# A change to a kernel

A Trainium2 kernel in raw Bass. Each change is traced through the code before it is run; then its result is given, and at the end why.

## The inputs

From the reference program:

~~~python
D_MODEL = 1024
BATCH = 1
SEQ = 512
DEPTH = 1
D_MIX = D_MODEL
DIFF_WIDTH = D_MIX // 2
DIFF_HEADS = 4
DIFF_QK_DIM = 64
DIFF_V_DIM = DIFF_WIDTH // DIFF_HEADS
NSA_WIDTH = D_MIX - DIFF_WIDTH
NSA_HEADS = 8
NSA_HEAD_DIM = NSA_WIDTH // NSA_HEADS
NSA_KV_HEADS = 2
NSA_GROUP = NSA_HEADS // NSA_KV_HEADS
CMP_BLOCK = 32
CMP_STRIDE = 16
CMP_HIDDEN = 256
SEL_BLOCK = 64
SEL_TOPK = 8
N_LOCAL_BLOCKS = 2
FORCE_BONUS = 1000.0
WINDOW = 512
Q_BLOCK = 128
SEL_Q_BLOCK = 32
RMS_EPS = 1e-6
NEG_BIG = -1e30
COL_DIFF_Q = DIFF_HEADS * 2 * DIFF_QK_DIM
COL_DIFF_K = DIFF_HEADS * 2 * DIFF_QK_DIM
COL_DIFF_V = DIFF_WIDTH
COL_DIFF_Z = DIFF_WIDTH
COL_NSA_Q = NSA_WIDTH
COL_NSA_KV = 6 * NSA_KV_HEADS * NSA_HEAD_DIM
COL_NSA_Z = NSA_WIDTH
COL_NSA_GATE = 3 * NSA_HEADS
IN_COLS = COL_DIFF_Q + COL_DIFF_K + COL_DIFF_V + COL_DIFF_Z + COL_NSA_Q + COL_NSA_KV + COL_NSA_Z + COL_NSA_GATE
D_CONV = 512
CONV_K = 3
N_HEADS = 8
HEAD_DIM = 64
D_ATTN = N_HEADS * HEAD_DIM
N_IDX_HEADS = 8
def setup_inputs(seed=0):
    out = dict(first_inputs(seed))
    for name, value in second_inputs(seed + 1).items():
        if name != "x":
            out[name + "_2"] = value
    return out
def setup_inputs(seed=0):
    import zlib
    import numpy as np
    out = dict(_drawn_inputs(seed))
    spreads = {}
    factors = {'norm_g': 2.673,
     'diff_q_norm_g': 4.71,
     'diff_k_norm_g': 5.756,
     'diff_lambda_q1': 34.09,
     'diff_lambda_k2': 3.112,
     'diff_subln_g': 4.824,
     'nsa_q_norm_g': 8.0,
     'nsa_k_norm_g': 8.0,
     'cmp_pos': 3.667,
     'cmp_b1': 8.0,
     'g_mix_2': 2.696,
     'b_gate_2': 8.0,
     'g_ffn_2': 11.792,
     'g_final_2': 7.745,
     'rel_bias_2': 3.434}
    for name, (base, spread) in spreads.items():
        noise = np.random.default_rng([zlib.crc32(name.encode()), seed]).standard_normal(out[name].shape)
        drawn = base * np.exp(spread * noise) if base else spread * noise
        out[name] = __import__('jax').numpy.asarray(drawn.astype(out[name].dtype))
    for name, factor in factors.items():
        out[name] = (out[name] * factor).astype(out[name].dtype)
    return out
~~~

## The kernel

This version passes the check below. Parts that the changes do not touch are left out, as marked.

~~~python
import math
from collections import Counter
from contextlib import ExitStack
import concourse.bass as bass
import numpy as np
from concourse import mybir
P = 128
T = 512
D = 1024
NT = T // P
ND = D // P
DH = 64
# ... lines 13 to 16 left out
CMP_BLOCK, CMP_STRIDE, CMP_HIDDEN = 32, 16, 256
# ... lines 18 to 24 left out
DFF = 2816
NFF = DFF // P
# ... lines 27 to 29 left out
PIECE = 512
# ... lines 31 to 36 left out
C_CB, C_CC, C_CX, C_Q, C_K, C_V, C_IQ, C_IK, C_IW, C_GA, C_GB = (
    0, 512, 1024, 1536, 2048, 2112, 2176, 2688, 2752, 2760, 3784)
R_NORM, R_MIX, R_FFN, R_BGATE, R_CONV, R_B1, R_POS = 0, 8, 16, 24, 40, 52, 56
# ... lines 40 to 65 left out
        self.c0, self.m, self.kind, self.idx = c0, m, kind, idx
class Unit:
    def __init__(self, name, parts, nk, width, tiles, k0=0, first=True, last=True, act=False, token=False):
        self.name, self.parts, self.nk, self.width, self.tiles = name, parts, nk, width, tiles
        self.k0, self.first, self.last, self.act, self.token = k0, first, last, act, token
class Job:
    def __init__(self, which, parts, br=0, compressed=False):
        self.which, self.parts, self.br, self.compressed = which, parts, br, compressed
# ... lines 74 to 79 left out
def build(nc, a, out):
# ... lines 81 to 88 left out
    def token_units(name, w, c0, kind, half, ktiles=ND, act=False):
# ... lines 90 to 101 left out
    dq_u, dk_u, nq_u, nz_u, z_u = ([feature_unit(name, w1in, c0, kind, j) for j in range(2)] for name, c0, kind in (
        ("diff_q", C_DQ, "dq"), ("diff_k", C_DK, "dk"), ("nsa_q", C_NQ, "nq"), ("nsa_z", C_NZ, "nz"),
        ("diff_z", C_DZ, "z")))
    kv_u = Unit("cmp_kv", [(rows_of(w1in, 0, ND, C_KV, 256), 0, 256)], ND, 256,
                [Tile(0, P, "cmp", 0), Tile(P, P, "cmp", 1)])
    nk_u, nv_u = two_parts("nsa_k", 256, 512, "kd"), two_parts("nsa_v", 384, 640, "vd")
    nv_u.tiles, nv_u.token = [Tile(0, P, "vd", i) for i in range(NT)], True
# ... lines 109 to 113 left out
    out1_u = token_units("out_1", a["w_out"][0], 0, "residual", 0) + token_units("out_1", a["w_out"][0], 512, "residual", 1)
# ... lines 115 to 119 left out
    gate_u = [feature_unit("gates", w2in, C_GA, "gate", j) for j in range(8)]
    branch_u = [Unit(name, [(rows_of(w, 0, 4, 512 * half, 512), 0, 512)], 4, 512,
                     [Tile(P * j, P, name, 4 * half + j) for j in range(4)], k0=k0)
                for name, w, k0 in (("branch_a", a["w_branch_a_2"][0], 0), ("branch_b", a["w_branch_b_2"][0], 4))
                for half in range(2)]
    out2_u = (token_units("out_2", a["w_out_2"][0], 0, "residual", 0)
              + token_units("out_2", a["w_out_2"][0], 512, "residual", 1))
    FFN_STEPS = DFF // 256
    FFN_PIECES = ND * 256 // PIECE
    ffn_u = [Unit("ffn", None, ND, 256, None) for _ in range(2 * FFN_STEPS)]
    down_u = (token_units("down", a["w_ffn_down_2"][0], 0, "residual", 0, ktiles=NFF, act=True)
              + token_units("down", a["w_ffn_down_2"][0], 512, "residual", 1, ktiles=NFF, act=True))
    plan, units = [], []
    count, turn = Counter(), Counter()
    left = {b: [] for b in range(8)}
# ... lines 135 to 145 left out
        waits, left[b] = left[b], None
# ... lines 147 to 150 left out
    def tick():
# ... lines 152 to 155 left out
        for _, do in due:
            do()
    def flush():
        while pending:
# ... lines 160 to 180 stand in the diff
        t.ax = ("early", count["ax"] % 4)
        count["ax"] += 1
# ... lines 183 to 191 left out
        elif t.kind in AUX_COPY:
# ... lines 193 to 195 left out
        elif t.kind in ("cmp", "kik", "z", "nz"):
# ... lines 197 to 209 left out
        elif t.kind in ("branch_a", "branch_b"):
# ... lines 211 to 221 left out
        left[t.aux_bank] = [("aux_copied", t.copied)]
# ... lines 223 to 228 left out
        for b, _ in banks:
# ... lines 230 to 265 left out
    def project(us, banks, size, before=None):
# ... lines 267 to 279 left out
                    t.done = upto("tile_done") if end and u.last else None
# ... lines 281 to 301 left out
    h_hi_at, h_lo_at = {}, {}
# ... lines 303 to 306 left out
        h_lo_at[what, m] = ("h_lo_done", upto("h_lo_done"))
# ... lines 308 to 317 left out
            t.done = upto("tile_done")
# ... lines 319 to 342 left out
    for which in ("diff", "nsa", "dsa"):
# ... lines 344 to 352 left out
    for which in ("diff", "nsa", "dsa"):
# ... lines 354 to 365 left out
    def attend(which, n=1):
        for _ in range(n):
# ... lines 368 to 382 left out
    left[COL_BANK] = [("col_done", 1)]
    left[4], left[0] = [("rows_done", 1)], [("rows_done", 2)]
# ... lines 385 to 390 left out
        col_waits, left[COL_BANK] = left[COL_BANK], [("col_done", 2)]
# ... lines 392 to 396 left out
        t.bank, t.waits = 6, left[6] + left[7]
        left[6] = left[7] = None
        for half in range(2):
# ... lines 400 to 411 left out
        left[7] = [("kc_done", 1)]
# ... lines 413 to 420 left out
        left[6] = [("kc_squares", 2)]
        emit("values")
    def scores(b):
        waits = left[6] + left[7]
        left[6] = left[7] = [("cmp_lg_done", b + 1)]
        emit("cmp", b=b, part=0, waits=waits)
        for part in range(1, 3):
# ... lines 428 to 438 left out
    left[4], left[5], left[6] = None, None, None
    left[3] = left[7] = [("diff_evac", len(jobs["diff"]))]
    AUXB[0] = (2,)
    turn[RING2] = 0
    def ahead(which, steps, start=0):
# ... lines 444 to 466 left out
    last_of_block = count["tile_done"]
    def heads_out(h):
        t = Tile(0, P, "heads", h)
        t.bank, t.waits = take(RING2)
        t.done = upto("tile_done")
        t.ve = upto("mix_done")
        left[t.bank] = [("mix_done", t.ve)]
        emit("heads_out", t=t)
        return t
    at = 0
# ... lines 477 to 498 left out
    left[4] = left[5] = pt_at[last.t:last.t + 2]
    left[3] = left[6] = pt_at[nsa_last[2].t:nsa_last[2].t + 2]
    left[2] = left[7] = [("o_out", NSA_HEADS // 2)]
# ... lines 502 to 511 left out
    left[4] = left[5] = left[6] = left[7] = None
    at_index = [0]
    def index():
        for _ in range(2):
            if at_index[0] < 3 * DSA_HEADS // 2:
                emit("index", m=at_index[0])
                at_index[0] += 1
        if at_index[0] == 3 * DSA_HEADS // 2:
            at_index[0] += 1
            emit("select")
# ... lines 522 to 537 left out
    left[3] = left[6] = pt_at[t_n - 2:t_n]
    left[2] = left[7] = [("o_out", (NSA_HEADS + DSA_HEADS) // 2)]
    left[4] = left[5] = [("lg_done", sub_n)]
    last_gate, last_gate_evac = count["tile_done"], count["sc_evac"]
# ... lines 542 to 547 left out
    for m in range(4, ND):
# ... lines 549 to 552 left out
    transposed_norm(R_FFN, banks_after(out2_u[-1].tiles[-1].bank, RING4))
    ffn_last, turned_last[0] = turned_last[0], None
# ... lines 555 to 566 stand in the diff
    units_before_ffn = order[:ffn_u[0].n]
    merged_tiles = out2_u[0].tiles + out2_u[-1].tiles
    ctx = ExitStack()
    with ctx:
        def sb(name, shape, dt=F32):
            return ctx.enter_context(nc.sbuf_tensor(name, shape, dt))
        def sem(name):
            return ctx.enter_context(nc.semaphore(name))
# ... lines 575 to 579 left out
        raw = sb("raw", [P, 2, 2048])
        w_hi = sb("w_hi", [P, 2, 2048], F32R)
        w_lo = sb("w_lo", [P, 2, 2048], F32R)
# ... lines 583 to 589 stand in the diff
        st = sb("st", [P, 304])
# ... lines 591 to 595 left out
        vec_rows = PT[0:NROWS, 0, 0:P]
# ... lines 597 to 603 left out
        def region(start, *shape):
            n = int(np.prod(shape))
            v = pool[:, start:start + n]
            if len(shape) == 2:
                v = v.rearrange("p (a b) -> p a b", b=shape[1])
            if len(shape) == 3:
                v = v.rearrange("p (a b c) -> p a b c", b=shape[1], c=shape[2])
            return v
# ... lines 612 to 639 left out
        split_sources = dict(mix=[mix(k) for k in range(ND)],
                             branches=[ya[:, m, :] for m in range(4)] + [ot2[:, m, :] for m in range(4)],
# ... lines 642 to 647 stand in the diff
            o = {1: 0, 2: 256, 3: 640}[i]
# ... lines 649 to 652 left out
        bank = [ctx.enter_context(nc.psum_tensor(f"bank{j}", [P, T], F32)) for j in range(8)]
# ... lines 654 to 684 left out
        raw_in = [sem("raw_in0"), sem("raw_in1")]
        hi_done, lo_done, part_done, tile_done = sem("hi_done"), sem("lo_done"), sem("part_done"), sem("tile_done")
        lo_dve = sem("lo_dve")
# ... lines 688 to 698 left out
        pt_dve = sem("pt_dve")
        diff_evac, o_out, mix_done = sem("diff_evac"), sem("o_out"), sem("mix_done")
        flat_done, hid_mm, hid_done, kc_mm = sem("flat_done"), sem("hid_mm"), sem("hid_done"), sem("kc_mm")
        hid_copied, hid_turned = sem("hid_copied"), sem("hid_turned")
        kc_squares, kc_avg, kc_root, kc_done = sem("kc_squares"), sem("kc_avg"), sem("kc_root"), sem("kc_done")
        cmp_s_done, cmp_lg_done, cmp_ex_done, cmp_p_done = sem("cmp_s_done"), sem("cmp_lg_done"), sem("cmp_ex_done"), sem("cmp_p_done")
        diff_sums, diff_root, diff_recip, diff_out = sem("diff_sums"), sem("diff_root"), sem("diff_recip"), sem("diff_out")
        table_in, rows_mm = sem("table_in"), sem("rows_mm")
        rows_done, scratch_in, bias_in = sem("rows_done"), sem("scratch_in"), sem("bias_in")
# ... lines 708 to 714 stand in the diff
        bias_dram = nc.dram_tensor("bias_dram", [DSA_HEADS, BIASW], F32, kind="Internal").ap()
        by_name = dict(hi_done=hi_done, lo_done=lo_done, lo_dve=lo_dve, aux_in=aux_in, ve_evac=ve_evac, sc_evac=sc_evac, hid_done=hid_done, res_done=res_done,
                       branch_done=branch_done, aux_root=aux_root, aux_done=aux_done, aux_copied=aux_copied,
                       norm_done=norm_done, cmp_lg_done=cmp_lg_done, h_lo_done=h_lo_done,
# ... lines 719 to 725 stand in the diff
        def slot(t, n, u):
            return t[:, n % 2, 0:u.nk * u.width].rearrange("p (k c) -> p k c", c=u.width)
        def act_pieces(u):
            o = 4 * (u.act0 % 2)
            return [(o + k, u.k0 + k, 1) for k in range(u.nk)] if u.act0 == 0 else [(o, u.k0, u.nk)]
        def act_done_at(u, j):
            return j + 1 if u.act0 == 0 else down_u[0].nk + u.act0
# ... lines 733 to 749 left out
        @block.sync
# ... lines 751 to 757 stand in the diff
                    sp.dma_start(slot(raw, 0, u)[:, half:u.nk, :], src[:, half:u.nk, :]).then_inc(raw_in[0], 16)
                    return
                for src, c0, width in u.parts:
                    sp.dma_start(slot(raw, u.n, u)[:, :, c0:c0 + width], src).then_inc(raw_in[u.n % 2], 16)
            def small_loads():
                rows = [(R_MIX, a["g_mix_2"][0].rearrange("(r c) -> r c", c=P)),
                        (R_FFN, a["g_ffn_2"][0].rearrange("(r c) -> r c", c=P)),
# ... lines 765 to 776 left out
                for half in range(2):
                    cols = slice(DH * half, DH * half + DH)
# ... lines 779 to 788 left out
            for u in units_before_ffn:
                load(u)
                if u.n == 0:
                    sp.dma_start(const[:, K_ONES:K_END], a["const"][:, K_ONES:K_END]).then_inc(const_in, 16)
                    small_loads()
                if u.n == 1:
                    sp.dma_start(cmp_w2[:, :, :, :], a["cmp_w2"][0].rearrange("k (h p) d -> p k h d", p=P))\
                      .then_inc(w1_in[0], 16)
                if 1 <= u.n < 5:
                    kv, half = divmod(u.n - 1, 2)
                    w1 = a["cmp_w1"][0, kv].rearrange("(q p) n -> p q n", p=P)
# ... lines 800 to 811 stand in the diff
            for i in range(NT - 1):
                sp.wait_ge(y_act, i + 1)
                if i == NT - 2:
                    sp.wait_ge(y_done, 1)
                sp.dma_start(out[0, P * i:P * i + P, :], zs[:, i, :]).then_inc(out_done, 16)
            sp.wait_ge(y_done, 2)
            sp.dma_start(out[0, T - P:T, LAST_COLS:D], zs[:, NT - 1, LAST_COLS:D]).then_inc(out_done, 16)
            sp.wait_ge(out_done, 16 * (NT + 1))
        @block.gpsimd
        def _(pool_e):
            def split_lo(u):
                size = u.nk * u.width
                for o in range(0, size, PIECE):
# ... lines 825 to 827 left out
                    cols = slice(o, min(o + PIECE, size))
# ... lines 829 to 840 left out
            for kind, e in plan:
# ... lines 842 to 851 left out
                if kind == "attended" and e["which"] == "nsa":
                    last = jobs["nsa"][-1]
                    pool_e.wait_ge(scratch_in, 16)
                    pool_e.wait_ge(s_done, last.r + 2)
                    pool_e.wait_ge(pv_done, last.n + 1)
                    pool_e.dma_start(bh, bass.AP(bias_dram.tensor, 0, [[1, P], [BIASW, DSA_HEADS], [1, T]]))\
                          .then_inc(bias_in, 16)
                if kind == "ffn":
                    n0 = e["n"]
                    def ffn_lo(n, value):
                        pool_e.wait_ge(hi_done, value)
                        for o in range(0, ND * 256, PIECE):
# ... lines 864 to 872 stand in the diff
            def split_first(o):
                sc.wait_ge(raw_in[0] if o >= ND * 128 else w0_in, 16)
                act_fn(w_hi[:, 0, o:o + PIECE], raw[:, 0, o:o + PIECE], ACT.Copy).then_inc(hi_done, 1)
            def split_hi(u, cols):
                sc.wait_ge(raw_in[u.n % 2], u.arrived)
                if u.n >= 2:
# ... lines 879 to 887 stand in the diff
            def evacuate(t):
# ... lines 889 to 1048 left out
            for kind, e in plan:
# ... lines 1050 to 1094 left out
                if kind == "index":
                    i, w = 1 + e["m"] // 4, P * (2 + e["m"] // 4)
                    for r in (2 * e["m"], 2 * e["m"] + 1):
                        sc.wait_ge(ix_s, r + 1)
                        if r >= 4:
                            sc.wait_ge(ix_acc, r - 3)
# ... lines 1101 to 1122 stand in the diff
            count_, sums_ = [0], [0]
# ... lines 1124 to 1127 left out
            def spread(x, *dims):
                return bass.AP(x.tensor, x.offset, [list(x.ap[0])] + [list(d) for d in dims])
# ... lines 1130 to 1371 left out
            def split_act_lo(u):
                for j, (o, k, nk) in enumerate(act_pieces(u)):
                    ve.wait_ge(a_hi_done, act_done_at(u, j))
                    v.tensor_tensor(h_lo[:, o:o + nk, :], act[:, k:k + nk, :], h_hi[:, o:o + nk, :].bitcast(F32),
                                    ALU.subtract).then_inc(a_lo_done, 1)
# ... lines 1377 to 1435 left out
            for kind, e in plan:
# ... lines 1437 to 1507 left out
                if kind == "select":
# ... lines 1509 to 1517 left out
                    for i in range(1, NT):
# ... lines 1519 to 1535 stand in the diff
            def turn_block(t, i):
                return nc.tensor.transpose(bank[t.bank][:, P * i:P * i + P], zs[:, i, P * t.idx:P * t.idx + P], ident)
            def turn_last(t):
                wait_free(pe, t.waits)
                for i in range(NT):
                    ins = turn_block(t, i)
                ins.then_inc(tile_done, 1)
# ... lines 1543 to 1549 left out
            def matmuls(u, t, j, ks, end, part, fresh):
                first, last = u.first and ks[0] == 0, u.last and end
# ... lines 1552 to 1562 left out
                for n, (k, p) in enumerate(products):
                    if j == 0 and (p == 0 or u.n == 0 and p == 2):
                        low = (u.lo_by, u.lo0 + ((k + 1) * u.width - 1) // PIECE + 1)
# ... lines 1566 to 1783 left out
            for kind, e in plan:
# ... lines 1785 to 1803 left out
                    nth, ts = e["nth"], e["tiles"]
# ... lines 1805 to 1834 left out
                if kind == "index_starts":
                    pe.wait_ge(sc_evac, iq_u[1].tiles[-1].sc)
                    pe.wait_ge(ve_evac, kik_u.tiles[0].ve)
                    wait_free(pe, e["waits"])
                if kind == "index":
                    i, w = 1 + e["m"] // 4, P * (2 + e["m"] // 4)
                    for half in range(2):
                        r = 2 * e["m"] + half
                        rows = slice(DH * half, DH * half + DH)
                        if r >= 4:
                            pe.wait_ge(ix_relu, r - 3 + (1 - half))
                        mm(bank[4 + r % 4][:, 0:w], iq[rows, e["m"] % 4, P * i:P * i + P], ik2[rows, 0:w],
# ... lines 1847 to 1863 stand in the diff
                                for n, (k, p) in enumerate(products):
                                    if fresh_tile and n == 3 * ND // 2:
                                        turn_last(ffn_last)
                                    if fresh_tile and p < 2:
                                        wait_free(pe, [(h_hi_at, h_lo_at)[p][R_FFN, k]])
# ... lines 1869 to 1880 stand in the diff
        "w_out_2", "rel_bias_2", "g_ffn_2", "w_ffn_gate_2", "w_ffn_up_2", "w_ffn_down_2", "g_final_2"]
# ... lines 1882 to 1888 left out
    ins = {name: nc.dram_tensor(f"in_{name}", x.shape, mybir.dt.from_np(x.dtype), kind="ExternalInput").ap()
           for name, x in arrays.items()}
# ... lines 1891 to 1894 left out
~~~

## The check

Each version is built for the chip and then run in the instruction-level simulator with its race detector on. The run must end, and the outputs must be finite and agree with the reference within bounds. A version can fail by a data race, a semaphore race, a deadlock, NaN or inf, wrong values, a read of memory that it has not written, or a refusal by the build. The simulator fills memory that was never written with NaN and refuses most reads of bytes that still belong to an earlier tile.

## Change 1, to the kernel above

~~~diff
--- before.py
+++ after.py
@@ -160,21 +160,25 @@
             tick()
     order = (dq_u[:1] + [kv_u] + dk_u[:1] + dq_u[1:] + dk_u[1:] + nq_u + [nk_u] + dv_u + [nv_u] + nz_u + z_u
              + out1_u + iq_u + [kik_u] + q_u + cb_u + cc_u + cx_u + gate_u + branch_u + out2_u + ffn_u + down_u)
-    beside_attention = nv_u, *nz_u, *z_u, *gate_u[3:]
-    hi_in_pieces = order[0], *beside_attention, out1_u[0], branch_u[0]
+    low_on_dve = nv_u, *nz_u, *z_u, *gate_u[3:], down_u[0]
+    hi_in_pieces = order[0], *low_on_dve, out1_u[0], branch_u[0]
+    in_forms = ffn_u[2:]
     ring_in, lo_pieces = [0, 0], Counter()
     for n, u in enumerate(order):
         u.n = n
-        u.lo_by = "lo_dve" if u in beside_attention else "lo_done"
+        u.lo_by = "lo_dve" if u in low_on_dve else "lo_done"
         u.lo0 = lo_pieces[u.lo_by]
-        lo_pieces[u.lo_by] += -(-u.nk * u.width // PIECE)
+        lo_pieces[u.lo_by] += 0 if u in in_forms else -(-u.nk * u.width // PIECE)
         u.lo_end = lo_pieces[u.lo_by]
         u.hi0 = order[n - 1].hi_end if n else 0
-        u.hi_n = ND * 256 // PIECE if u in hi_in_pieces else 1
+        u.hi_n = 0 if u in in_forms else ND * 256 // PIECE if u in hi_in_pieces else 1
         u.hi_end = u.hi0 + u.hi_n
         ring_in[n % 2] += 16 * (len(u.parts) if u.parts else 1)
         u.arrived = ring_in[n % 2]
         u.act0 = down_u.index(u) if u.act else None
+        u.raw_free = [(u.lo_by, u.lo_end)]
+    for j, u in enumerate(in_forms):
+        u.raw_free = [("form_lo_pool", j + 1)]
     next_of = {u.n: order[u.n + 1] if u.n + 1 < len(order) else None for u in order}
     ax_left = {}
     def ax_slot(t):
@@ -555,12 +559,13 @@
     ffn_at = dict(tile=count["tile_done"], n=ffn_u[0].n, waits=[left[b] for b in range(4)])
     assert ffn_u[0].n == out2_u[-1].n + 1
     emit("ffn", **ffn_at)
-    count["tile_done"] += 4 * FFN_STEPS
+    count["tile_done"] += 4
     fresh[0] = None
-    left[0], left[1] = [("gsilu", NFF - 1)], [("gsilu", NFF)]
-    left[2], left[3] = [("act_done", NFF - 1)], [("act_done", NFF)]
-    for j, u in enumerate(ffn_u):
-        u.used = ("tile_done", ffn_at["tile"] + 2 * j + 2)
+    FORM_UNITS = len(in_forms)
+    last_gate_form = FORM_UNITS - 2
+    left[0], left[1] = [("c21_done", last_gate_form + 1)], [("c_done", 3 * last_gate_form + 3)]
+    left[2], left[3] = [("c_done", 3 * last_gate_form + 1)], [("act_done", 2)]
+    ffn_u[-1].used = ("prod_done", 7 * FORM_UNITS)
     turn[RING4] = 0
     project(down_u, RING4, 4)
     flush()
@@ -583,7 +588,9 @@
         h_hi = sb("h_hi", [P, ND, T], F32R)
         h_lo = sb("h_lo", [P, ND, T], F32R)
         xres = sb("xres", [P, NT, D])
+        zs_at = nc.sbuf_base
         zs = sb("zs", [P, NT, D])
+        pool_at = nc.sbuf_base
         pool = sb("pool", [P, 16384])
         L = sb("L", [P, LRING, T])
         PT = sb("PT", [P, PRING, T])
@@ -642,6 +649,33 @@
                              merged=[gate(m) for m in range(ND)])
         act = region(0, NFF, T)
         gfin = region(NFF * T, D)
+        HALF = T // 2
+        forms_12 = nc.alloc_sbuf_tensor_at("forms_12", [P, 2, 2, ND // 2, HALF], F32R, offset=zs_at)
+        forms_34 = nc.alloc_sbuf_tensor_at("forms_34", [P, 2, 2, ND // 2, HALF], F32R, offset=pool_at + 12288 * 4)
+        token_f32 = {name: region(1024 * (n + 1), ND // 2, HALF)
+                     for n, name in enumerate(("a21", "a22", "s1", "a11", "s2", "s3", "a12", "s4"))}
+        def token_form(name, part):
+            n = ("s1", "s2", "s3", "s4").index(name)
+            return (forms_12, forms_34)[n // 2][:, part, n % 2, :, :]
+        def token_block(k, half):
+            return slice(4 * k, 4 * k + 4), slice(HALF * half, HALF * half + HALF)
+        BLOCK = {name: (b + 4 * (1 - ffn_u[0].n % 2)) % 8 for name, b in (
+            ("b11", 4), ("b21", 5), ("t2", 6), ("b22", 7), ("t1", 0), ("t3", 1), ("t4", 2))}
+        def w_block(w, name, n=1):
+            o = 512 * BLOCK[name]
+            return w[:, :, :].rearrange("p a n -> p (a n)")[:, o:o + 512 * n]
+        T2_AT, T1_AT, T3_AT, T4_AT = 2, 3, 4, 5
+        PRODUCTS = (("b11", "a11", 0), ("b21", "a12", 2), ("t2", "s2", 0), ("t1", "s1", 1),
+                    ("t3", "s3", 0), ("b22", "s4", 1), ("t4", "a22", 0))
+        FORM_BANKS = ((0, 1, 2), (4, 5, 6))
+        SNAP_1, SNAP_2, SNAP_5 = 0, 1, 2
+        def snap(i, j):
+            return PT[:, i, HALF * j:HALF * j + HALF]
+        LAST_FORM = FFN_STEPS - 2
+        def up_part(s, o, width=HALF):
+            if isinstance(s, int):
+                return pool[:, 2 * T * (s + 1) + o:2 * T * (s + 1) + o + width]
+            return pool[:, bass.ds(s * (2 * T) + (2 * T + o), width)]
         def causal_window(i):
             return slice(T - P - P * i, T)
         def work_of(i):
@@ -708,7 +742,10 @@
         ix_s, ix_relu, ix_acc, topk_done = sem("ix_s"), sem("ix_relu"), sem("ix_acc"), sem("topk_done")
         conv_done = sem("conv_done")
         gsilu, act_done, a_hi_done, a_lo_done = sem("gsilu"), sem("act_done"), sem("a_hi_done"), sem("a_lo_done")
-        ffn_half = sem("ffn_half")
+        form_sum, form_hi, form_lo, form_lo_pool = sem("form_sum"), sem("form_hi"), sem("form_lo"), sem("form_lo_pool")
+        tokens_sum, tokens_hi, tokens_lo = sem("tokens_sum"), sem("tokens_hi"), sem("tokens_lo")
+        tokens_lo_pool = sem("tokens_lo_pool")
+        prod_done, snap_done, c_done, c21_done = sem("prod_done"), sem("snap_done"), sem("c_done"), sem("c21_done")
         last_half, last_res = sem("last_half"), sem("last_res")
         gain_done, recip_last, y_act = sem("gain_done"), sem("recip_last"), sem("y_act")
         gfin_in, y_done, out_done = sem("gfin_in"), sem("y_done"), sem("out_done")
@@ -719,7 +756,8 @@
                        h_hi_done=h_hi_done, col_done=col_done,
                        rows_done=rows_done, mix_done=mix_done, gsilu=gsilu, act_done=act_done, part_done=part_done,
                        tile_done=tile_done, diff_evac=diff_evac, pt_done=pt_done, pt_dve=pt_dve, lg_done=lg_done, o_out=o_out, ix_relu=ix_relu, kc_done=kc_done,
-                       kc_squares=kc_squares)
+                       kc_squares=kc_squares, form_lo=form_lo, form_lo_pool=form_lo_pool, prod_done=prod_done,
+                       c_done=c_done, c21_done=c21_done)
         def wait_free(engine, waits):
             for name, value in waits:
                 engine.wait_ge(by_name[name], value)
@@ -751,7 +789,7 @@
         def _(sp):
             def load(u):
                 if u.n >= 2:
-                    wait_free(sp, [(order[u.n - 2].lo_by, order[u.n - 2].lo_end)])
+                    wait_free(sp, order[u.n - 2].raw_free)
                 if u.n == 0:
                     src, half = u.parts[0][0], u.nk // 2
                     sp.dma_start(slot(raw, 0, u)[:, 0:half, :], src[:, 0:half, :]).then_inc(w0_in, 16)
@@ -800,12 +838,17 @@
                     sp.dma_start(cmp_w1[kv][half], w1[:, 8 * half:8 * half + 8, :]).then_inc(w1_in[u.n - 1], 16)
             wg, wu = a["w_ffn_gate_2"][0], a["w_ffn_up_2"][0]
             n0 = ffn_u[0].n
-            with sp.Fori(0, FFN_STEPS) as f:
-                for j, w in enumerate((wg, wu)):
-                    sp.wait_ge(lo_done, f * (2 * FFN_PIECES) + order[n0 - 2 + j].lo_end)
-                    sp.dma_start(raw[:, (n0 + j) % 2, :].rearrange("p (k c) -> p k c", c=256),
-                                 w.rearrange("(k p) n -> p k n", p=P)[:, :, bass.ds(f * 256, 256)])\
-                      .then_inc(raw_in[(n0 + j) % 2], 16)
+            def ffn_load(j, cols):
+                sp.dma_start(raw[:, (n0 + j) % 2, :].rearrange("p (k c) -> p k c", c=256),
+                             (wg, wu)[j].rearrange("(k p) n -> p k n", p=P)[:, :, cols]).then_inc(raw_in[(n0 + j) % 2], 16)
+            for f in range(2):
+                for j in range(2):
+                    sp.wait_ge(lo_done, order[n0 - 2 + 2 * f + j].lo_end)
+                    ffn_load(j, slice(256 * f, 256 * f + 256))
+            with sp.Fori(0, FFN_STEPS - 2) as s:
+                for j in range(2):
+                    sp.wait_ge(form_lo_pool, s * 2 + (j + 1))
+                    ffn_load(j, bass.ds(s * 256 + 512, 256))
             sp.dma_start(gfin, a["g_final_2"].to_broadcast([P, D])).then_inc(gfin_in, 16)
             for u in down_u:
                 load(u)
@@ -864,9 +907,23 @@
                             cols = slice(o, o + PIECE)
                             nc.gpsimd.tensor_tensor(w_lo[:, n % 2, cols], raw[:, n % 2, cols],
                                                     w_hi[:, n % 2, cols].bitcast(F32), ALU.subtract).then_inc(lo_done, 1)
-                    with pool_e.Fori(0, FFN_STEPS) as f:
-                        ffn_lo(n0 + 1, f * 2 + order[n0 + 1].hi_end)
-                        ffn_lo(n0, f * 2 + order[n0 + 2].hi_end)
+                    def form_low(half, unit_hi, unit_lo):
+                        pool_e.wait_ge(form_lo, unit_lo)
+                        pool_e.wait_ge(form_hi, unit_hi)
+                        x = raw[:, half, :].rearrange("p (k c) -> p k c", c=256)[:, 4:8, P:2 * P]
+                        nc.gpsimd.tensor_tensor(w_block(w_lo, "b22").rearrange("p (k c) -> p k c", c=P), x,
+                                                w_block(w_hi, "b22").rearrange("p (k c) -> p k c", c=P).bitcast(F32),
+                                                ALU.subtract).then_inc(form_lo_pool, 1)
+                    ffn_lo(n0 + 1, order[n0 + 1].hi_end)
+                    for n, name in ((3, "s3"), (4, "s4")):
+                        pool_e.wait_ge(tokens_hi, n)
+                        nc.gpsimd.tensor_tensor(token_form(name, 1), token_f32[name], token_form(name, 0).bitcast(F32),
+                                                ALU.subtract).then_inc(tokens_lo_pool, 1)
+                    form_low(n0 % 2, 4, 1)
+                    form_low((n0 + 1) % 2, 9, 5)
+                    with pool_e.Fori(1, FFN_STEPS - 1) as s:
+                        form_low(n0 % 2, s * 10 + 4, s * 8 + 1)
+                        form_low((n0 + 1) % 2, s * 10 + 9, s * 8 + 5)
         @block.scalar
         def _(sc):
             act_fn = nc.scalar.activation
@@ -879,9 +936,7 @@
                     wait_free(sc, [order[u.n - 2].used])
                 act_fn(w_hi[:, u.n % 2, cols], raw[:, u.n % 2, cols], ACT.Copy).then_inc(hi_done, 1)
             def split_act_hi(u):
-                if u.act0 == 0:
-                    sc.wait_ge(ffn_half, FFN_STEPS)
-                else:
+                if u.act0 > 0:
                     wait_free(sc, [order[u.n - 2].used])
                 for o, k, nk in act_pieces(u):
                     act_fn(h_hi[:, o:o + nk, :], act[:, k:k + nk, :], ACT.Copy).then_inc(a_hi_done, 1)
@@ -1101,22 +1156,100 @@
                         act_fn(L[:, r % 4, 0:w], bank[4 + r % 4][:, 0:w], ACT.Relu).then_inc(ix_relu, 1)
                 if kind == "ffn":
                     n0, t0 = e["n"], e["tile"]
-                    def ffn_step(f, first=False):
-                        sc.wait_ge(raw_in[(n0 + 1) % 2], f * 16 + ffn_u[1].arrived)
-                        sc.wait_ge(tile_done, f * 4 + t0)
-                        act_fn(w_hi[:, (n0 + 1) % 2, :], raw[:, (n0 + 1) % 2, :], ACT.Copy).then_inc(hi_done, 1)
-                        for j in range(2):
-                            sc.wait_ge(tile_done, f * 4 + (t0 + j + 1))
-                            if not first:
-                                sc.wait_ge(act_done, f * 2)
-                            act_fn(L[:, j, :], bank[j][:, :], ACT.Silu).then_inc(gsilu, 1)
-                        sc.wait_ge(raw_in[n0 % 2], f * 16 + (ffn_u[0].arrived + 16))
-                        sc.wait_ge(tile_done, f * 4 + (t0 + 2))
-                        act_fn(w_hi[:, n0 % 2, :], raw[:, n0 % 2, :], ACT.Copy).then_inc(hi_done, 1)
-                    ffn_step(0, first=True)
-                    with sc.Fori(1, FFN_STEPS) as f:
-                        ffn_step(f)
-                    split_act_hi(down_u[0])
+                    def high(name, src, n=1):
+                        act_fn(w_block(w_hi, name, n).rearrange("p (k c) -> p k c", c=P), src, ACT.Copy).then_inc(form_hi, 1)
+                    def summed(at, n=1):
+                        return L[:, at:at + n, :].rearrange("p a (k c) -> p (a k) c", c=P)
+                    def weights(half, k0, k1, c0):
+                        return raw[:, half, :].rearrange("p (k c) -> p k c", c=256)[:, k0:k1, c0:c0 + P]
+                    def keep(i, j, bank_at):
+                        act_fn(snap(i, j), bank[bank_at][:, 0:HALF], ACT.Copy).then_inc(snap_done, 1)
+                    def silu_of_rest(s):
+                        sc.wait_ge(c_done, s * 6 + 3)
+                        act_fn(L[:, 0, 0:HALF], L[:, 0, 0:HALF], ACT.Silu)
+                        act_fn(L[:, 1, :], L[:, 1, :], ACT.Silu).then_inc(gsilu, 1)
+                    def form_unit(s, j, more=True, first=False):
+                        A, B, _ = FORM_BANKS[j]
+                        half, k = (n0 + 1 - j) % 2, 1 - j
+                        sc.wait_ge(prod_done, s * 14 + (7 * j + 1))
+                        if not first:
+                            sc.wait_ge(c_done, s * 6 + (3 * j - 3))
+                        keep(SNAP_1, j, A)
+                        if j == 1:
+                            silu_of_rest(s)
+                        if more:
+                            sc.wait_ge(raw_in[half], s * 16 + (ffn_u[k].arrived + 16 + 16 * j))
+                            sc.wait_ge(prod_done, s * 14 + (7 * j + 2))
+                            high("b11", weights(half, 0, 8, 0), 2)
+                        else:
+                            last_activations(0)
+                            last_activations(1)
+                        sc.wait_ge(prod_done, s * 14 + (7 * j + 3))
+                        keep(SNAP_2, j, A)
+                        if more:
+                            sc.wait_ge(form_sum, s * 6 + (3 * j + 5))
+                            high("t2", summed(T2_AT))
+                        else:
+                            last_activations(2)
+                            last_activations(3)
+                        sc.wait_ge(prod_done, s * 14 + (7 * j + 4))
+                        keep(SNAP_5, j, B)
+                        if more:
+                            sc.wait_ge(prod_done, s * 14 + (7 * j + 5))
+                            high("t1", summed(T1_AT, 2), 2)
+                        else:
+                            sc.wait_ge(raw_in[down_u[0].n % 2], down_u[0].arrived)
+                            for piece in range(3):
+                                down_high(piece)
+                        sc.wait_ge(prod_done, s * 14 + (7 * j + 6))
+                        if more:
+                            high("b22", weights(half, 4, 8, P))
+                        else:
+                            down_high(3)
+                        sc.wait_ge(prod_done, s * 14 + (7 * j + 7))
+                        if j == 0:
+                            sc.wait_ge(act_done, s + 2)
+                            act_fn(L[:, 0, HALF:T], bank[A][:, 0:HALF], ACT.Silu).then_inc(c21_done, 1)
+                        else:
+                            act_fn(up_part(s, HALF), bank[A][:, 0:HALF], ACT.Copy).then_inc(c21_done, 1)
+                        if more:
+                            sc.wait_ge(form_sum, s * 6 + (3 * j + 6))
+                            high("t4", summed(T4_AT))
+                    def last_activations(piece):
+                        act_fn(h_hi[:, piece, :], act[:, piece, :], ACT.Copy).then_inc(a_hi_done, 1)
+                    def down_high(piece):
+                        cols = slice(PIECE * piece, PIECE * piece + PIECE)
+                        act_fn(w_hi[:, down_u[0].n % 2, cols], raw[:, down_u[0].n % 2, cols], ACT.Copy).then_inc(hi_done, 1)
+                    sc.wait_ge(raw_in[(n0 + 1) % 2], ffn_u[1].arrived)
+                    sc.wait_ge(tile_done, t0)
+                    act_fn(w_hi[:, (n0 + 1) % 2, :], raw[:, (n0 + 1) % 2, :], ACT.Copy).then_inc(hi_done, 1)
+                    def token_high(n, name):
+                        sc.wait_ge(tokens_sum, n)
+                        act_fn(token_form(name, 0), token_f32[name], ACT.Copy).then_inc(tokens_hi, 1)
+                    token_high(3, "s1")
+                    token_high(5, "s2")
+                    sc.wait_ge(tile_done, t0 + 1)
+                    act_fn(L[:, 0, :], bank[0][:, :], ACT.Silu).then_inc(gsilu, 1)
+                    token_high(6, "s3")
+                    token_high(8, "s4")
+                    sc.wait_ge(tile_done, t0 + 2)
+                    act_fn(L[:, 1, :], bank[1][:, :], ACT.Silu).then_inc(gsilu, 1)
+                    sc.wait_ge(raw_in[n0 % 2], ffn_u[2].arrived)
+                    high("b11", weights(n0 % 2, 0, 8, 0), 2)
+                    sc.wait_ge(form_sum, 2)
+                    high("t2", summed(T2_AT))
+                    sc.wait_ge(tile_done, t0 + 4)
+                    high("t1", summed(T1_AT, 2), 2)
+                    high("b22", weights(n0 % 2, 4, 8, P))
+                    sc.wait_ge(form_sum, 3)
+                    high("t4", summed(T4_AT))
+                    form_unit(0, 0, first=True)
+                    form_unit(0, 1, first=True)
+                    with sc.Fori(1, LAST_FORM) as s:
+                        form_unit(s, 0)
+                        form_unit(s, 1)
+                    form_unit(LAST_FORM, 0)
+                    form_unit(LAST_FORM, 1, more=False)
         @block.vector
         def _(ve):
             v = nc.vector
@@ -1519,17 +1652,133 @@
                         ins = v.tensor_scalar(pm_of(i), work_of(i), TAKEN / 2, BIG, ALU.is_gt, ALU.mult)
                     ins.then_inc(topk_done, 1)
                 if kind == "ffn":
-                    t0 = e["tile"]
-                    def gated(f, j, x):
-                        ve.wait_ge(tile_done, f * 4 + (t0 + j + 3))
-                        ve.wait_ge(gsilu, f * 2 + (j + 1))
-                        v.tensor_tensor(x, bank[2 + j][:, :], L[:, j, :], ALU.mult).then_inc(act_done, 1)
-                    with ve.Fori(0, FFN_STEPS - 1) as f:
-                        for j in range(2):
-                            gated(f, j, pool[:, bass.ds(f * (2 * T) + T * j, T)])
-                    gated(FFN_STEPS - 1, 0, act[:, NFF - 2, :])
-                    split_act_lo(down_u[0])
-                    gated(FFN_STEPS - 1, 1, act[:, NFF - 1, :])
+                    n0, t0 = e["n"], e["tile"]
+                    def gated(j):
+                        ve.wait_ge(tile_done, t0 + j + 3)
+                        ve.wait_ge(gsilu, j + 1)
+                        v.tensor_tensor(act[:, j, :], bank[2 + j][:, :], L[:, j, :], ALU.mult).then_inc(act_done, 1)
+                    def blocks_of(x):
+                        return x.rearrange("p (k c) -> p k c", c=P)
+                    def weights(half, k, c):
+                        return raw[:, half, :].rearrange("p (k c) -> p k c", c=256)[:, 4 * k:4 * k + 4, P * c:P * c + P]
+                    def sums_13(half, arrived):
+                        ve.wait_ge(raw_in[half], arrived)
+                        w = raw[:, half, 0:1]
+                        v.tensor_tensor(L[:, T1_AT:T3_AT + 1, :].rearrange("p a (k c) -> p a k c", c=P),
+                                        spread(raw[:, half, P:P + 1], [1024, 2], [256, 4], [1, P]),
+                                        spread(w, [P, 2], [256, 4], [1, P]), ALU.subtract).then_inc(form_sum, 1)
+                    def sum_2(half, at):
+                        ve.wait_ge(form_sum, at)
+                        v.tensor_tensor(blocks_of(L[:, T2_AT, :]), blocks_of(L[:, T3_AT, :]), weights(half, 0, 0), ALU.add)\
+                         .then_inc(form_sum, 1)
+                    def sum_4(half, at):
+                        ve.wait_ge(form_sum, at)
+                        v.tensor_tensor(blocks_of(L[:, T4_AT, :]), weights(half, 1, 0), blocks_of(L[:, T2_AT, :]), ALU.subtract)\
+                         .then_inc(form_sum, 1)
+                    def low(name, x, at, n=1):
+                        ve.wait_ge(form_hi, at)
+                        v.tensor_tensor(blocks_of(w_block(w_lo, name, n)), x, blocks_of(w_block(w_hi, name, n)).bitcast(F32),
+                                        ALU.subtract).then_inc(form_lo, 1)
+                    def low_raw(half, at):
+                        low("b11", raw[:, half, :].rearrange("p (k c) -> p k c", c=256)[:, :, 0:P], at, 2)
+                    def low_sum(name, at_L, at, n=1):
+                        low(name, L[:, at_L:at_L + n, :].rearrange("p a (k c) -> p (a k) c", c=P), at, n)
+                    def out_part(s, j, o):
+                        if j == 0:
+                            return L[:, o // T, o % T:o % T + HALF]
+                        return up_part(s, o)
+                    def total(s, j, o, bank_at, i):
+                        v.tensor_tensor(out_part(s, j, o), bank[bank_at][:, 0:HALF], snap(i, j), ALU.add).then_inc(c_done, 1)
+                    def form_unit(s, j, more=True):
+                        A, B, C = FORM_BANKS[j]
+                        half, k = (n0 + 1 - j) % 2, 1 - j
+                        sums, highs = 3 * j + 3, 5 * j + 5
+                        if more:
+                            ve.wait_ge(form_lo, s * 8 + (4 * j + 4))
+                            sums_13(half, s * 16 + (ffn_u[k].arrived + 16 + 16 * j))
+                            sum_2(half, s * 6 + (sums + 1))
+                        else:
+                            last_activations(0)
+                            last_activations(1)
+                        ve.wait_ge(prod_done, s * 14 + (7 * j + 2))
+                        ve.wait_ge(snap_done, s * 6 + (3 * j + 1))
+                        if j == 0:
+                            ve.wait_ge(act_done, s + 2)
+                        total(s, j, 0, C, SNAP_1)
+                        if more:
+                            sum_4(half, s * 6 + (sums + 2))
+                            low_raw(half, s * 10 + (highs + 1))
+                            low_sum("t2", T2_AT, s * 10 + (highs + 2))
+                        else:
+                            last_activations(2)
+                            last_activations(3)
+                        ve.wait_ge(prod_done, s * 14 + (7 * j + 5))
+                        ve.wait_ge(snap_done, s * 6 + (3 * j + 3))
+                        total(s, j, T + HALF, A, SNAP_5)
+                        if more:
+                            low_sum("t1", T1_AT, s * 10 + (highs + 3), 2)
+                        else:
+                            down_low(0)
+                            down_low(1)
+                        ve.wait_ge(prod_done, s * 14 + (7 * j + 6))
+                        total(s, j, T, B, SNAP_2)
+                        if j == 1:
+                            if not more:
+                                down_low(2)
+                                down_low(3)
+                            ve.wait_ge(gsilu, s + 3)
+                            ve.wait_ge(c21_done, s * 2 + 2)
+                            ve.wait_ge(c_done, s * 6 + 6)
+                            x = up_part(s, 0, 2 * T)
+                            v.tensor_tensor(x, x, L[:, 0:2, :].rearrange("p a n -> p (a n)"), ALU.mult).then_inc(act_done, 1)
+                        if more:
+                            low_sum("t4", T4_AT, s * 10 + (highs + 5))
+                    def last_activations(k):
+                        ve.wait_ge(a_hi_done, k + 1)
+                        v.tensor_tensor(h_lo[:, k, :], act[:, k, :], h_hi[:, k, :].bitcast(F32), ALU.subtract).then_inc(a_lo_done, 1)
+                    def down_low(piece):
+                        u, cols = down_u[0], slice(PIECE * piece, PIECE * piece + PIECE)
+                        ve.wait_ge(hi_done, u.hi0 + piece + 1)
+                        v.tensor_tensor(w_lo[:, u.n % 2, cols], raw[:, u.n % 2, cols], w_hi[:, u.n % 2, cols].bitcast(F32),
+                                        ALU.subtract).then_inc(lo_dve, 1)
+                    def token_quarter(name, k, half):
+                        k, half = token_block(k, half)
+                        v.tensor_tensor(token_f32[name], h_hi[:, k, half].bitcast(F32), h_lo[:, k, half].bitcast(F32), ALU.add)\
+                         .then_inc(tokens_sum, 1)
+                    def token_sum(name, x, y, op, at):
+                        ve.wait_ge(tokens_sum, at)
+                        v.tensor_tensor(token_f32[name], token_f32[x], token_f32[y], op).then_inc(tokens_sum, 1)
+                    def token_low(name, at):
+                        ve.wait_ge(tokens_hi, at)
+                        v.tensor_tensor(token_form(name, 1), token_f32[name], token_form(name, 0).bitcast(F32), ALU.subtract)\
+                         .then_inc(tokens_lo, 1)
+                    wait_free(ve, [h_lo_at[R_FFN, ND - 1]])
+                    token_quarter("a21", 0, 1)
+                    token_quarter("a22", 1, 1)
+                    token_sum("s1", "a21", "a22", ALU.add, 2)
+                    token_quarter("a11", 0, 0)
+                    token_sum("s2", "s1", "a11", ALU.subtract, 4)
+                    token_sum("s3", "a11", "a21", ALU.subtract, 4)
+                    token_quarter("a12", 1, 0)
+                    token_sum("s4", "a12", "s2", ALU.subtract, 7)
+                    token_low("s1", 1)
+                    token_low("s2", 2)
+                    sums_13(n0 % 2, ffn_u[2].arrived)
+                    sum_2(n0 % 2, 1)
+                    gated(0)
+                    sum_4(n0 % 2, 2)
+                    low_raw(n0 % 2, 1)
+                    low_sum("t2", T2_AT, 2)
+                    gated(1)
+                    low_sum("t1", T1_AT, 3, 2)
+                    low_sum("t4", T4_AT, 5)
+                    form_unit(0, 0)
+                    form_unit(0, 1)
+                    with ve.Fori(1, LAST_FORM) as s:
+                        form_unit(s, 0)
+                        form_unit(s, 1)
+                    form_unit(LAST_FORM, 0)
+                    form_unit(LAST_FORM, 1, more=False)
         @block.tensor
         def _(pe):
             mm = nc.tensor.matmul
@@ -1847,17 +2096,14 @@
                            start=True, stop=True).then_inc(ix_s, 1)
                 if kind == "ffn":
                     t0, n0 = e["tile"], e["n"]
-                    def ffn_step(f, first=False):
+                    def standard_step():
                         for j in range(2):
-                            pe.wait_ge(lo_done, f * (2 * FFN_PIECES) + order[n0 + j].lo_end)
+                            pe.wait_ge(lo_done, order[n0 + j].lo_end)
                             hi = w_hi[:, (n0 + j) % 2, :].rearrange("p (k c) -> p k c", c=256)
                             lo = w_lo[:, (n0 + j) % 2, :].rearrange("p (k c) -> p k c", c=256)
                             for m in range(2):
-                                if first:
-                                    wait_free(pe, e["waits"][2 * j + m])
-                                else:
-                                    pe.wait_ge((gsilu, act_done)[j], f * 2 + (m - 1))
-                                fresh_tile = first and j == 0 and m == 0
+                                wait_free(pe, e["waits"][2 * j + m])
+                                fresh_tile = j == 0 and m == 0
                                 products = [(k, p) for k in range(ND) for p in range(3)]
                                 if fresh_tile:
                                     products = fresh_order(range(ND))
@@ -1869,12 +2115,65 @@
                                     w, x = ((hi, h_hi), (hi, h_lo), (lo, h_hi))[p]
                                     ins = mm(bank[2 * j + m][:, :], w[:, k, P * m:P * m + P], x[:, k, :],
                                              start=n == 0, stop=n == len(products) - 1)
-                                    if j == 1 and m == 1 and k == 3 and p == 2:
-                                        ins.then_inc(ffn_half, 1)
                                 ins.then_inc(tile_done, 1)
-                    ffn_step(0, first=True)
-                    with pe.Fori(1, FFN_STEPS) as f:
-                        ffn_step(f)
+                    token_corners = dict(a11=(0, 0), a12=(1, 0), a22=(1, 1))
+                    def product(nth, j):
+                        name, tokens, at = PRODUCTS[nth]
+                        w = [w_block(x, name).rearrange("p (k c) -> p k c", c=P) for x in (w_hi, w_lo)]
+                        if tokens in token_corners:
+                            k, half = token_block(*token_corners[tokens])
+                            x = [h_hi[:, k, half], h_lo[:, k, half]]
+                        else:
+                            x = [token_form(tokens, part) for part in range(2)]
+                        for k in range(4):
+                            for n, (a_, b_) in enumerate(((0, 0), (0, 1), (1, 0))):
+                                fresh_bank = nth in (0, 1, 3) and k == 0 and n == 0
+                                ins = mm(bank[FORM_BANKS[j][at]][:, 0:HALF], w[a_][:, k, :], x[b_][:, k, :],
+                                         start=fresh_bank, stop=nth in (1, 5, 6) and k == 3 and n == 2, skip_group_check=True)
+                        ins.then_inc(prod_done, 1)
+                    def form_unit(s, j):
+                        n = None if not isinstance(s, int) else 2 * s + j
+                        sets, lows = s * 2 + j, s * 8 + 4 * j
+                        pe.wait_ge(form_lo, lows + 1)
+                        if n == 0:
+                            pe.wait_ge(gsilu, 1)
+                        elif n != 1:
+                            pe.wait_ge(c21_done, sets - 1)
+                        product(0, j)
+                        if n == 0:
+                            pe.wait_ge(act_done, 1)
+                        elif n != 1:
+                            pe.wait_ge(c_done, s * 6 + (3 * j - 5))
+                        product(1, j)
+                        pe.wait_ge(form_lo, lows + 2)
+                        pe.wait_ge(snap_done, s * 6 + (3 * j + 1))
+                        if n == 0:
+                            pe.wait_ge(tokens_lo, 2)
+                        product(2, j)
+                        pe.wait_ge(form_lo, lows + 3)
+                        if n == 0:
+                            pe.wait_ge(gsilu, 2)
+                        elif n != 1:
+                            pe.wait_ge(c_done, s * 6 + (3 * j - 3))
+                        product(3, j)
+                        pe.wait_ge(snap_done, s * 6 + (3 * j + 2))
+                        if n == 0:
+                            pe.wait_ge(tokens_lo_pool, 2)
+                        product(4, j)
+                        pe.wait_ge(form_lo_pool, s * 2 + (j + 1))
+                        pe.wait_ge(snap_done, s * 6 + (3 * j + 3))
+                        product(5, j)
+                        pe.wait_ge(form_lo, lows + 4)
+                        pe.wait_ge(c_done, s * 6 + (3 * j + 2))
+                        product(6, j)
+                    standard_step()
+                    form_unit(0, 0)
+                    form_unit(0, 1)
+                    with pe.Fori(1, LAST_FORM) as s:
+                        form_unit(s, 0)
+                        form_unit(s, 1)
+                    form_unit(LAST_FORM, 0)
+                    form_unit(LAST_FORM, 1)
 _INS = ["x", "norm_g", "w_in", "diff_q_norm_g", "diff_k_norm_g", "diff_lambda_q1", "diff_lambda_k1",
         "diff_lambda_q2", "diff_lambda_k2", "diff_subln_g", "nsa_q_norm_g", "nsa_k_norm_g", "cmp_pos", "cmp_w1",
         "cmp_b1", "cmp_w2", "w_out", "g_mix_2", "w_in_2", "b_gate_2", "conv_w_2", "w_branch_a_2", "w_branch_b_2",
~~~

### Trace

1. The diff, in order.
- Plan: `low_on_dve` gains `down_u[0]`; `in_forms = ffn_u[2:]` carry no `hi_done`/`lo_done` counts; `raw_free` is added.
- `emit("ffn")`: `tile_done` +4; new `left[0..3]`; `ffn_u[-1].used`.
- SBUF: `forms_12` over `zs`, `forms_34` over the tail of `pool`, `token_f32` in `pool`, blocks of `w_hi`/`w_lo`, L slots 0 to 5, `snap` in PT slots 0 to 2.
- Semaphores: form_*, tokens_*, `prod_done`, `snap_done`, `c_done`, `c21_done`; `ffn_half` goes.
- SP: four unrolled loads, then a loop of 9 trips. Pool, ACT, DVE and PE: one standard step, then 20 units of seven products, on banks 0-2 and 4-6.

2. Trip counts. `FFN_STEPS` = 11, so there are 20 form units and `LAST_FORM` = 9: s=0, s=1..8 looped, s=9. SP's last trip s=8 loads columns 2560 to 2815. Pool's `Fori(1, 10)` plus the first pair gives `form_lo_pool` = 20. ACT gives `form_hi` 5+19·5 = 100; Pool's last wait is 9·10+9 = 99. `prod_done` ends at 140, matching `ffn_u[-1].used`.

3. Is the algebra right? `sums_13` reads raw at P with steps 1024/256 and subtracts raw at 0 with P/256: T1 = b12-b11, T3 = b22-b12. T2 = T3+b11, T4 = b21-T2. Tokens: S1=a21+a22, S2=S1-a11, S3=a11-a21, S4=a12-S2. This is Winograd's form with T4 negated. C11 = bank C + SNAP_1. C22 = bank A after product 4 + SNAP_5. C12 = bank B + SNAP_2. C21 is bank A after `t4`. Destinations 0, T+HALF, T, HALF match feature block and token half. Values agree.

4. PSUM flags. `fresh_bank` is true at products 0, 1 and 3, the first writes of A, C and B. Later products accumulate on the same 256 columns. The PSUM page permits a synchronised read in mid-group, which is what `keep` does.

5. Can a bank be read while PE writes it? Product 2 waits `snap_done` 6s+3j+1; product 4 waits +2; product 5 (bank B) waits +3; product 6 waits `c_done` 6s+3j+2, the total that read A. On reuse, product 0 waits `c21_done` 2s+j-1, product 1 `c_done` 6s+3j-5, product 3 6s+3j-3: for s=1, j=0 these are 1, 1 and 3, exactly the previous readers. At n=0, `gsilu` 1, `act_done` 1 and `gsilu` 2 free banks 0, 2 and 1. At n=1, banks 4 to 6 have no wait of their own; `form_lo` 5 comes from DVE after its earlier reads, and its `form_hi` from ACT after its own. Closed.

6. Weight blocks. For odd n0, b11, b21, t2, b22 occupy half n0 and t1, t3, t4 half n0+1. First `high("b11")` follows `tile_done` t0+2, ending unit 0; `t1` follows t0+4. Later overwrites follow `prod_done` 2, 3, 5, 6, 7, each the last reader. Low parts follow `form_hi` +1, +2, +3, +5, with Pool at +4. PE waits `lows+1..4` and `form_lo_pool`. No block is early.

7. Raw. Pool's last read of a unit waits `form_lo` of b11, and DVE issues `sum_4` before `low_raw`; hence `form_lo_pool` covers every reader. SP's s=0 waits 1 and 2 for units 4 and 5. `down_u[0]` waits 19, `down_u[1]` 20. Arrival waits: s=8, j=1 needs `ffn_u[0].arrived`+160, unit 20; s=9, j=0 needs `ffn_u[1].arrived`+160, unit 21. Both arrive.

8. Aliases. `token_f32` spans 1024..9215 of `pool`; act ends at 11264, `gfin` at 12288, and `forms_34` fills 12288..16383. Does `up_part` hit a token still needed? s=0 writes a21's words, s=5 s3's; Pool's read of s3 is fenced by `tokens_lo_pool` 2 before product 4 of n=0. `forms_12` is 4096 words, the size of `zs`; ACT writes it after `tile_done` t0, which includes `turn_last`'s transposes. Who used these pool words and PT/L slots earlier is largely left out; the printed chain through out2 and the norm puts the split reads before `h_lo_at[R_FFN, ND - 1]`.

9. Token order. `tokens_sum`: a21 1, a22 2, s1 3, a11 4, s2 5, s3 6, a12 7, s4 8; waits 2, 4, 4, 7 and ACT's 3, 5, 6, 8 match. Each dependent DVE sum waits on its semaphore, as the VectorE page's stale-read warning requires.

10. L and snaps. Gate totals wait `act_done` s+2, the product of s-1. `silu_of_rest` waits `c_done` 6s+3. The in-place Silu pair increments only on the second; the PSUM page gives ScalarE a strict FIFO, and DVE additionally waits `c21_done` 2s+2. SNAP reuse waits all three prior totals. T slots are rewritten after `form_lo` 4j+4. The up product waits `gsilu` s+3 and `c_done` 6s+6. These close.

11. Does the last unit destroy live tokens? `last_activations` overwrites h_hi pieces 0 to 3 from `prod_done` 1 on. a11 is k 0..3 and used only by product 0; a12 and a22 use k 4..7. Safe. `down_high` 0..2 land on b11, b21, t2 after product 3; piece 3 lands on b22 after product 5. `down_u[0]` has `hi_n` 4 and DVE makes its `lo_dve`.

12. Removing `("act_done", NFF)`: can act[20..21] be read early? Later `split_act_lo` stands behind the s=9 product on DVE, PE needs its `a_lo_done`, and ACT's final down piece waits for `used` two units earlier. Ordered. Banks 0 to 2 wait `c21_done` 19, `c_done` 57 and 55, their last readers.

13. Deadlock. For unit (0,0): PE 0,1 → snap 1, `total` C → `low_raw`; product 2 → snap 2, `high t2`; 3 → snap 5; 4 → total A; Pool b22 → 5; 6 → c21. `sum_2` precedes every `high("t2")`. At s=9, j=1, DVE's `down_low(3)` needs `hi_done` after product 5, before ACT's c21. No cycle.

14. Operands: each `total` has one PSUM input, Pool touches SBUF only, and lows go to F32R as before. `alloc_sbuf_tensor_at` and `skip_group_check` are not defined in printed lines. The riskiest access is overwriting h_hi during the last unit; a11's sole use in product 0 closes it. The forecast is a pass, with residual doubt over unseen scratch users and aliased offsets.

Verdict before the run: it passes the check (chance of passing: 80 in 100).

### Result

The version passed the check.

## Why change 1 passed

A near version failed with a data race:

~~~text
RaceCondition: Single-core race (core 0)
WRITE(raw) without proper synchronization with prior op READ(raw) which is DVE instruction #952, but this WRITE is only synchronized with DVE instructions through #951. The current op is SDMA packets on HWDGE queue of SP (qSPDynamicHW) engines 0,1,2,3,4,5,6,7,8,9,10,11,12,13,14,15 (#89 on engine 0).
Prior Instruction I-3751 : DVE TensorTensor wait:S[form_sum]>=2 out=[dt.float32@L_set+2560:[[3584, 128], [1, 512]]] in=[dt.float32@raw_set+3072:[[4096, 128], [256, 4], [1, 128]], dt.float32@L_set+1024:[[3584, 128], [1, 512]]] op=AluOpType.subtract  update:S[form_sum]++1
[cut]
~~~

From that version to this one:

~~~diff
--- before.py
+++ after.py
@@ -1767,6 +1767,6 @@
                     sum_2(n0 % 2, 1)
                     gated(0)
+                    sum_4(n0 % 2, 2)
                     low_raw(n0 % 2, 1)
-                    sum_4(n0 % 2, 2)
                     low_sum("t2", T2_AT, 2)
                     gated(1)
~~~

The reuse that the message names is that of a half of `raw`. SP's `ffn_load` overwrites it after only `form_lo_pool`, `s * 2 + (j + 1)`. Pool's `form_low` raises that after `form_lo` and `form_hi`; its first call, `form_low(n0 % 2, 4, 1)`, needs `form_lo` 1. DVE gives that 1 in `low_raw(n0 % 2, 1)`. So `form_lo` 1 covers only those other DVE readers of this `raw` half that are issued before `low_raw`, which reads it too. In the passing version `sum_4(n0 % 2, 2)` stands just before it, after `sums_13` and `sum_2`. The VectorE queue is strict FIFO on the PSUM page, and the message counts DVE as synchronised "through" an instruction number.

In the near version `sum_4` came after `low_raw`. The message's prior READ waits `S[form_sum]>=2`, writes `L_set+2560` (slot 5, `T4_AT`, 5·512) and reads `raw_set+3072` (2048+1024: half 1, `weights(half, 1, 0)`). It is `sum_4`, #952; #951 is then likely `low_raw`. `form_hi` 4 does not cover it either: only ACT's fifth high, `t4`, waits `form_sum` 3. The racing SP write is likely `ffn_load(0, ...)` at s=0.

The rule, from code and message: where no other wait or drain covers the reader, the signal that frees a buffer must come from its last reader on that engine or from a compute instruction after it on that engine.

On a chip. No chip run of this version is shown, and a pass in the simulator leaves that open.

The trace in hindsight. Step 7 decided it: "DVE issues `sum_4` before `low_raw`; hence `form_lo_pool` covers every reader". The near version fails once that order is reversed. Step 14 names overwriting h_hi as "the riskiest access"; the near run points at `raw` instead, which step 7 had closed. Recounted and right: `form_hi` 100 against Pool's last wait of 99, `form_lo_pool` 20, `prod_done` 140, units 20 and 21 at `arrived`+160, `c_done` 57 and 55. Step 8's earlier users of `pool`, PT and L, and step 5's earlier users of banks 4 to 6, rest partly on left-out lines. The pass settles these for the checker only.

To carry over. When one semaphore chain frees a buffer for a new load, list every reader on the signalling engine and check that none is issued after the instruction whose increment starts the chain; swapping two neighbouring lines can leave one reader uncovered.
